# A change to a kernel

A Trainium2 kernel in raw Bass. Each change is traced through the code before it is run; then its result is given, and at the end why.

## The inputs

From the reference program:

~~~python
D_MODEL = 1024
BATCH = 1
SEQ = 2048
DEPTH = 2
DEC_BATCH = 8
DEC_SEQ = 8
PAST_LEN = 8192
PAGE_SIZE = 128
ATTN_HEADS = 8
KV_HEADS = 2
HEAD_DIM = 64
Q_PER_KV = ATTN_HEADS // KV_HEADS
ATTN_WIDTH = ATTN_HEADS * HEAD_DIM
KV_WIDTH = KV_HEADS * HEAD_DIM
WINDOW = 128
ROPE_THETA = 10000.0
HG_HEADS = 4
HG_DK = 128
HG_DV = 128
HG_KW = HG_HEADS * HG_DK
HG_VW = HG_HEADS * HG_DV
HG_CHUNK = 64
MIX_WIDTH = ATTN_WIDTH + HG_VW
IN_COLS = 2 * ATTN_WIDTH + 2 * KV_WIDTH + 2 * HG_KW + 2 * HG_VW
PLE_DIM = 256
DN_ALPHA = (2 * DEPTH) ** 0.25
DN_BETA = (8 * DEPTH) ** -0.25
NORM_EPS = 1e-5
NEG_INF = -1e30
kernel_name = 'hymba_swa_sink_hgrn2_deepnorm_decode_step'
_drawn_inputs = setup_inputs
def setup_inputs(seed: int = 0) -> dict:
    key = jax.random.key(seed)
    ks = jax.random.split(key, 20)
    cache_w = min(WINDOW, PAST_LEN)
    f32 = jnp.float32
    col_scale = jnp.concatenate([
        jnp.ones((ATTN_WIDTH + KV_WIDTH,), f32),
        jnp.full((KV_WIDTH,), DN_BETA, f32),
        jnp.ones((ATTN_WIDTH + 2 * HG_KW,), f32),
        jnp.full((HG_VW,), DN_BETA, f32),
        jnp.ones((HG_VW,), f32)])
    w_in = jax.random.normal(ks[7], (DEPTH, D_MODEL, IN_COLS), f32) * D_MODEL ** -0.5 * col_scale
    return {
        'x_prompt': jax.random.normal(ks[0], (BATCH, SEQ, D_MODEL), f32),
        'x_sample': jax.random.normal(ks[1], (DEC_BATCH, DEC_SEQ, D_MODEL), f32),
        'cache_k_win': jax.random.normal(ks[2], (DEPTH, DEC_BATCH, cache_w, KV_HEADS, HEAD_DIM), f32),
        'cache_v_win': jax.random.normal(ks[3], (DEPTH, DEC_BATCH, cache_w, KV_HEADS, HEAD_DIM), f32),
        'state_hgrn': 0.3 * jax.random.normal(ks[4], (DEPTH, DEC_BATCH, HG_HEADS, HG_DK, HG_DV), f32),
        'p_prompt': jax.random.normal(ks[5], (DEPTH, BATCH, SEQ, PLE_DIM), f32),
        'p_sample': jax.random.normal(ks[6], (DEPTH, DEC_BATCH, DEC_SEQ, PLE_DIM), f32),
        'w_in': w_in,
        'attn_sinks': 0.5 * jax.random.normal(ks[8], (DEPTH, ATTN_HEADS), f32),
        'attn_norm_g': 1.0 + 0.02 * jax.random.normal(ks[9], (DEPTH, ATTN_WIDTH), f32),
        'hg_lb_logits': 0.5 * jax.random.normal(ks[10], (DEPTH, HG_KW), f32),
        'hg_norm_g': 1.0 + 0.02 * jax.random.normal(ks[11], (DEPTH, HG_VW), f32),
        'w_out': jax.random.normal(ks[12], (DEPTH, MIX_WIDTH, D_MODEL), f32) * MIX_WIDTH ** -0.5 * DN_BETA,
        'ln_g': 1.0 + 0.02 * jax.random.normal(ks[13], (DEPTH, D_MODEL), f32),
        'ln_b': 0.02 * jax.random.normal(ks[14], (DEPTH, D_MODEL), f32),
        'w_ple_proj': jax.random.normal(ks[15], (DEPTH, PLE_DIM, D_MODEL), f32) * PLE_DIM ** -0.5,
        'w_ple_gate': jax.random.normal(ks[16], (DEPTH, D_MODEL, D_MODEL), f32) * D_MODEL ** -0.5,
    }
def setup_inputs(seed=0):
    import zlib
    import numpy as np
    out = dict(_drawn_inputs(seed))
    spreads = {}
    factors = {'attn_sinks': 8.0, 'attn_norm_g': 8.0, 'hg_norm_g': 8.0}
    for name, (base, spread) in spreads.items():
        noise = np.random.default_rng([zlib.crc32(name.encode()), seed]).standard_normal(out[name].shape)
        drawn = base * np.exp(spread * noise) if base else spread * noise
        out[name] = __import__('jax').numpy.asarray(drawn.astype(out[name].dtype))
    for name, factor in factors.items():
        out[name] = (out[name] * factor).astype(out[name].dtype)
    return out
~~~

## The kernel

This version passes the check below. Parts that the changes do not touch are left out, as marked.

~~~python
from contextlib import ExitStack
import numpy as np
import concourse.bass as bass
from concourse import mybir
F32 = mybir.dt.float32
F32R = mybir.dt.float32r
BF16 = mybir.dt.bfloat16
I32 = mybir.dt.int32
ALU = mybir.AluOpType
ACT = mybir.ActivationFunctionType
AX = mybir.AxisListType
P = 128
DEPTH = 2
D = 1024
KC = D // P
SEQ = 2048
DEC_BATCH, DEC_SEQ = 8, 8
DEC = DEC_BATCH * DEC_SEQ
NT = SEQ // P + 1
PAIRS = (NT - 1) // 2
PAST = 8192
HEADS, KV, HD = 8, 2, 64
HALF = HD // 2
# ... lines 24 to 27 left out
GW = GH * DK
A_COLS = 2 * AW + 2 * KVW
R_COLS = 4 * GW
PLE = 256
PC = PLE // P
# ... lines 33 to 38 left out
NEAR = 32
# ... lines 40 to 56 left out
class Signal:
    def __init__(self, sem, begun=0):
        self.sem, self.begun = sem, begun
    def at(self, value):
        return self.sem, value + self.begun
def following_phase(S, counts):
    return {n: Signal(signal.sem, signal.begun + counts.get(n, 0)) for n, signal in S.items()}
def wait(eng, signal, value):
    if not isinstance(value, int) or value > 0:
        eng.wait_ge(*signal.at(value))
def wait_apart(eng, passed, signal, value):
    eng.wait_ge(*signal.at(value))
    eng.sem_inc(passed.sem, 1)
# ... lines 70 to 73 left out
def semaphores(nc, ctx, names):
    return {n: Signal(ctx.enter_context(nc.semaphore(n))) for n in names.split()}
def split_products(pe, out, xh, xl, wh, wl, chunks, first, last):
    for c in chunks:
        for a, b in ((xh, wh), (xh, wl), (xl, wh)):
            mm = pe.matmul(out, a[:, c, :], b[:, c, :], start=(first and c == chunks[0] and a is xh and b is wh),
                           stop=(last and c == chunks[-1] and a is xl))
    return mm
def counted(value, names):
    return {n: value for n in names.split()}
ATTENTION_COUNTS = {
# ... lines 85 to 92 left out
    "x_in0": 16 * (PAIRS + 1), "x_in1": 16 * PAIRS}
RECURRENCE_COUNTS = {
    **counted(NT, "x_split x_high z_q z_f z_g z_v zqf_sb qf_ps act_abs act_exp act_ln qT_sb lsig_done kx_done bounds_done gap_done"),
# ... lines 96 to 100 left out
    "x_in0": 16 * (NT - 1), "x_in1": 16, "w_high": KC, "w_split": KC}
OUTPUT_COUNTS = {
    **counted(NT, "m_high m_split mix_ps p_high p_split h_sum stats_done var_done ve_done rstd_done centred scaled h_done hT_ps"),
    **counted(NT, "h_high h_low gate_ps tanh_done ple_ps blend y_done"),
# ... lines 105 to 134 stand in the diff
class RecurrenceLead:
    def __init__(self, nc, layer, dram, S, weights, raw):
        with nc.psum_tensor(f"r{layer}_Z", [P, 2048], F32) as self.Z:
            pass
        self.raw = raw
        self.layer, self.dram, self.S, self.weights = layer, dram, S, weights
        self.xh, self.xl = ([weights.beside[f"{n}{k}"] for k in range(2)] for n in ("xh", "xl"))
        self.columns = {"q": slice(0, GW), "f": slice(GW, 2 * GW), "v": slice(2 * GW, 3 * GW), "g": slice(3 * GW, 4 * GW)}
        self.banks = {"q": self.Z[:, 0:512], "f": self.Z[:, 512:1024], "g": self.Z[:, 1024:1536], "v": self.Z[:, 1536:2048]}
        self.done = {"q": S["z_q"], "f": S["z_f"], "v": S["z_v"], "g": S["z_g"]}
    def load_x(self, sp, n):
        S = self.S
        sp.dma_start(self.raw[n][:, :, :], self.dram["xT0" if self.layer == 0 else "xT1"][token_tile(n)])\
            .then_inc((S["x_in0"], S["x_in1"])[n].sem, 16)
    def split_high(self, act, n):
        S = self.S
        act.wait_ge(*(S["x_in0"], S["x_in1"])[n].at(16))
        act.activation(self.xh[n][:, :, :], self.raw[n][:, :, :], ACT.Copy).then_inc(S["x_high"].sem, 1)
    def split_low(self, pool, n):
        S = self.S
        pool.wait_ge(*S["x_high"].at(n + 1))
        pool.tensor_tensor(self.xl[n][:, :, :], self.raw[n][:, :, :], self.xh[n][:, :, :].bitcast(F32), ALU.subtract).then_inc(S["x_split"].sem, 1)
    def project(self, pe, whats, c):
        S, w = self.S, self.weights
        pe.wait_ge(*S["x_high"].at(1))
        pe.wait_ge(*S["x_split"].at(1))
# ... lines 161 to 167 left out
class OutputLead:
    def __init__(self, nc, layer, dram, S, weights, second):
        with nc.psum_tensor(f"o{layer}_MX", [P, D], F32) as self.MX:
            pass
        with ExitStack() as space:
            def sb(name, shape, dt=F32):
                return space.enter_context(nc.sbuf_tensor(f"o{layer}_" + name, shape, dt))
            self.mraw = sb("mraw", [P, KC, P])
            mh, ml = (sb(f"{n}0", [P, KC, P], F32R) for n in ("mh", "ml"))
            self.hh, self.hl = sb("hh", [P, KC, P], F32R), sb("hl", [P, KC, P], F32R)
            self.stats, self.mv, self.rstd, self.ve = sb("stats", [P, 2, 6]), sb("mv", [P, 2]), sb("rstd", [P, 1]), sb("ve", [P, 1])
            self.yT = sb("yT", [P, KC, P])
            sb("between", [P, 24])
            self.xrow, self.ln_g, self.ln_b = sb("xrow", [P, D]), sb("ln_g", [P, D]), sb("ln_b", [P, D])
            self.mh, self.ml = ([a, sb(f"{n}1", [P, KC, P], F32R)] for n, a in (("mh", mh), ("ml", ml)))
            self.hb = [sb(f"hb{k}", [P, D]) for k in range(2)]
            self.th = sb("th", [P, D])
            sb("gates", [P, 640])
            self.praw, self.ph, self.pl = sb("praw", [P, PC, P]), sb("ph", [P, PC, P], F32R), sb("pl", [P, PC, P], F32R)
        self.layer, self.dram, self.S, self.weights = layer, dram, S, weights
        raw1, high1, low1 = second
        self.raw, self.high, self.low = (self.mraw, raw1), (mh, high1), (ml, low1)
# ... lines 190 to 198 left out
    def split_high(self, act, n):
        act.wait_ge(*self.S["m_in"].at(16 * n + 16))
        act.activation(self.high[n][:, :, :], self.raw[n][:, :, :], ACT.Copy).then_inc(self.S["m_high"].sem, 1)
    def split_low(self, pool, n):
        pool.wait_ge(*self.S["m_high"].at(n + 1))
        pool.tensor_tensor(self.low[n][:, :, :], self.raw[n][:, :, :], self.high[n][:, :, :].bitcast(F32), ALU.subtract)\
            .then_inc(self.S["m_split"].sem, 1)
    def split_p_high(self, act):
        act.wait_ge(*self.S["p_in"].at(16))
        act.activation(self.ph[:, :, :], self.praw[:, :, :], ACT.Copy).then_inc(self.S["p_high"].sem, 1)
    def split_p_low(self, pool):
        pool.wait_ge(*self.S["p_high"].at(1))
        pool.tensor_tensor(self.pl[:, :, :], self.praw[:, :, :], self.ph[:, :, :].bitcast(F32), ALU.subtract)\
            .then_inc(self.S["p_split"].sem, 1)
    def mix(self, pe, c):
        S, w = self.S, self.weights
# ... lines 215 to 226 stand in the diff
            return ctx.enter_context(nc.sbuf_tensor(f"a{layer}_" + name, shape, dt))
        def ps(name, cols):
            return ctx.enter_context(nc.psum_tensor(f"a{layer}_" + name, [P, cols], F32))
        near = weights.beside
        xraw, xh, xl = ([near[f"{n}{k}"] for k in range(2)] for n in ("xraw", "xh", "xl"))
# ... lines 232 to 253 left out
        Z = ps("Z", 1536)
        SC = ps("SC", 2048)
# ... lines 256 to 259 left out
        turned = SC[:, 0:1024].rearrange("p (h c) -> p h c", h=HEADS)
# ... lines 261 to 265 left out
        @block.sync
        def _(sp):
            def load_x(j, k):
                n = 2 * j + k
                wait(sp, S["x_split"], n - 1)
                sp.dma_start(xraw[k][:, :, :], dram["xT0" if layer == 0 else "xT1"][token_tile(n)])\
                        .then_inc((S["x_in0"], S["x_in1"])[k].sem, 16)
            def store_mix(j, k):
                n = 2 * j + k
                sp.wait_ge(*S["uT_out"].at(n + 1))
                for s in range(KV):
                    for e in range(2):
# ... lines 278 to 285 stand in the diff
                sp.dma_start(to[:, :, :], table[:, :, :]).then_inc(S["tables_in"].sem, 16)
            for to, table in ((behind, dram["masks"][:, 1, 0:P]), (ahead, dram["masks"][:, 2, 0:P]),
                              (dec_rows, dram["masks"][:, 3, :])):
                sp.dma_start(to[:, :], table).then_inc(S["tables_in"].sem, 16)
            load_x(0, 1)
            load_x(1, 0)
            if layer == 0:
                given.load_masks(sp)
# ... lines 294 to 296 left out
            load_x(1, 1)
            sp.wait_ge(*S["rope_sum"].at(1))
            sp.wait_ge(*S["v_moved"].at(1))
            for b in range(DEC_BATCH):
                rows = slice(b * DEC_SEQ, (b + 1) * DEC_SEQ)
                sp.dma_start(vn[:, b, :], v[0][rows, :]).then_inc(S["vn_in"].sem, 16)
                sp.dma_start(dram["ks"][layer, b, WIN - DEC_SEQ:WIN, :], qk[rows, AW:QK]).then_inc(S["win_st"].sem, 16)
                sp.dma_start(dram["vs"][layer, b, WIN - DEC_SEQ:WIN, :], v[0][rows, :]).then_inc(S["win_st"].sem, 16)
# ... lines 305 to 322 left out
            sp.wait_ge(*S["x_split"].at(NT))
# ... lines 324 to 327 left out
            sp.wait_ge(*S["z_g"].at(NT))
# ... lines 329 to 338 left out
        @block.gpsimd
        def _(pool):
            def split_low(j, k):
                n = 2 * j + k
                pool.wait_ge(*S["x_high"].at(n + 1))
                wait(pool, S["z_g"], n - 1)
                pool.tensor_tensor(xl[k][:, :, :], xraw[k][:, :, :], xh[k][:, :, :].bitcast(F32),
                                   ALU.subtract).then_inc(S["x_split"].sem, 1)
# ... lines 347 to 352 left out
                pool.tensor_tensor(qk[:, :], by_cos[:, :], by_sin[:, :], ALU.add).then_inc(S["rope_sum"].sem, 1)
            def root(j, k):
                n = 2 * j + k
# ... lines 356 to 362 stand in the diff
            rope_sum(0, 1)
            split_low(1, 1)
            rope_sum(1, 0)
            root(0, 0)
            with pool.Fori(1, PAIRS - 1) as j:
                root(j - 1, 1)
                split_low(j + 1, 0)
                rope_sum(j, 1)
                root(j, 0)
                split_low(j + 1, 1)
# ... lines 373 to 375 left out
            split_low(j + 1, 0)
            rope_sum(j, 1)
            root(j, 0)
            lead.split_low(pool, 0)
# ... lines 380 to 384 left out
        def _(act):
            def split_high(j, k):
                n = 2 * j + k
                act.wait_ge(*(S["x_in0"], S["x_in1"])[k].at(16 * j + 16))
                wait(act, S["z_g"], n - 1)
                act.activation(xh[k][:, :, :], xraw[k][:, :, :], ACT.Copy).then_inc(S["x_high"].sem, 1)
            def gate_tanh(j, k):
                n = 2 * j + k
                act.wait_ge(*S["z_g"].at(n + 1))
                wait(act, S["gate_done"], n)
                act.activation(th[:, :], Zg, ACT.Tanh, scale=0.5).then_inc(S["tanh_done"].sem, 1)
            def copy_v(j, k):
# ... lines 397 to 399 left out
                act.activation(vz[:, :], Z[:, QK:QK + KVW], ACT.Copy).then_inc(S["v_copied"].sem, 1)
            def move_v(j, k):
# ... lines 402 to 407 left out
                act.activation(v[k][:, :], vz[:, :], ACT.Copy).then_inc(S["v_moved"].sem, 1)
            def copy_qkT(j, k):
# ... lines 410 to 417 left out
                act.activation(kT[:, k, :], qkT[:, AW:QK], ACT.Copy).then_inc(S["qkT_sb"].sem, 1)
            def exps(j, k):
                n = 2 * j + k
                own, _ = slots(k)
# ... lines 422 to 430 left out
            def copy_attnT(j, k):
# ... lines 432 to 434 left out
                act.activation(attnT[:, :, :], T[:, :], ACT.Copy).then_inc(S["attnT_done"].sem, 1)
                wait(act, S["ms_done"], n)
# ... lines 437 to 447 stand in the diff
            move_v(0, 0)
            def rest(j, k):
# ... lines 450 to 455 left out
            act.activation(kcT[:, :, :], SC[:, 1024:2048], ACT.Copy).then_inc(S["kcT_sb"].sem, 1)
            copy_qkT(0, 0)
            split_high(1, 0)
# ... lines 459 to 466 left out
            act.activation(pT_dec[:, 0:2, :], scores[:, 0:2, 0:P], ACT.Copy).then_inc(S["pT_act"].sem, 1)
            act.activation(pnT[:, :, :], SC[0:DEC_SEQ, 1024:1536], ACT.Copy).then_inc(S["pnT_sb"].sem, 1)
# ... lines 469 to 479 left out
            act.activation(mixT[0][:, :, :], T[:, :], ACT.Copy).then_inc(S["uT_out"].sem, 1)
# ... lines 481 to 508 left out
        def _(dve):
            half = [slice(0, HALF), slice(HALF, HD)]
# ... lines 511 to 589 left out
            def scale_gate(j, k):
# ... lines 591 to 594 left out
                dve.tensor_scalar(u[:, :].rearrange("p (i s d) -> p s i d", s=KV, d=HD),
                                  gate[k][:, :].rearrange("p (s i d) -> p s i d", s=KV, d=HD), rstd[:, 0:1], None,
                                  ALU.mult).then_inc(S["scaled"].sem, 1)
            def gated(j, k):
# ... lines 599 to 601 left out
                wait(dve, (S["mix_st0"], S["mix_st1"])[k], 64 * j)
                dve.tensor_tensor(mixT[k][:, :, :].rearrange("p j t -> p (j t)"),
                                  attnT[:, :, :].rearrange("p j t -> p (j t)"), T[:, :], ALU.mult)\
# ... lines 605 to 610 stand in the diff
            dve.memset(ones[:, :], 1.0)
# ... lines 612 to 620 stand in the diff
            dve.scalar_tensor_tensor(out=sides[:, 0, :], in0=ahead[:, :], scalar=0.0, in1=C["ident"][:, :],
                                     op0=ALU.is_ge, op1=ALU.add).then_inc(S["masks_done"].sem, 1)
            dve.wait_ge(*S["masks_done"].at(1))
            dve.tensor_scalar(sides[:, 1, :], sides[:, 0, :], -1.0, 1.0, ALU.mult, ALU.add).then_inc(S["masks_done"].sem, 1)
# ... lines 625 to 639 left out
            dve.tensor_tensor(so[:, :, :], T[:, 0:4 * HD].rearrange("p (h d) -> p h d", d=HD),
                              rden[:, 0:4].unsqueeze(2).to_broadcast([P, 4, HD]), ALU.mult).then_inc(S["normed"].sem, 1)
# ... lines 642 to 646 left out
            dve.tensor_scalar(ms[:, :], ssq[:, :], 4.0 / AW, 4.0 * EPS, ALU.mult, ALU.add).then_inc(S["ms_done"].sem, 1)
            dve.wait_ge(*S["rstd_done"].at(1))
            dve.scalar_tensor_tensor(out=u[:, :], in0=attn[:, :], scalar=rstd[:, 0:1], in1=gate[0][:, :],
                                     op0=ALU.mult, op1=ALU.mult).then_inc(S["scaled"].sem, 1)
# ... lines 651 to 685 left out
        def _(pe):
# ... lines 687 to 697 left out
            def z_g(j, k, part):
# ... lines 699 to 704 left out
                    mm.then_inc(S["z_g"].sem, 1)
# ... lines 706 to 728 left out
            def score(j, k):
# ... lines 730 to 732 left out
                for i in range(4):
                    for s in range(KV):
                        rows = slice(HD * s, HD * s + HD)
# ... lines 736 to 738 left out
            def transpose_probs(j, k):
                n = 2 * j + k
                pe.wait_ge(*S["exp_done"].at(KV * n + KV))
                for s in range(KV):
                    pe.wait_ge(*S["divided"].at(KV * (n - 1) + s + 1))
                    for h in range(4 * s, 4 * s + 4):
                        t = pe.transpose(turned[:, h, :], probs[:, h, :], C["ident"][:, :])
                    t.then_inc(S["pT_ps"].sem, 1)
            def values(j, k):
# ... lines 748 to 751 left out
                for i, tile in enumerate((k, 1 - k)):
                    for s in range(KV):
                        d = slice(HD * s, HD * s + HD)
                        mm = pe.matmul(T[d, :], v[tile][:, d], pT[:, i, 4 * s:4 * s + 4, :].rearrange("p h t -> p (h t)"),
                                       start=(i == 0), stop=(i == 1))
                mm.then_inc(S["pv_done"].sem, 1)
            pe.wait_ge(*S["x_split"].at(1))
            pe.wait_ge(*S["x_high"].at(1))
            for c in range(KC):
                pe.wait_ge(*S["w_split"].at(c + 1))
# ... lines 762 to 767 stand in the diff
                        mm.then_inc(sem.sem, 1)
            pe.wait_ge(*S["zeroed"].at(1))
            pe.wait_ge(*S["masks_done"].at(1))
# ... lines 771 to 778 left out
            for c in range(4):
                kv, bh = c // 2, c % 2
                rows = slice(HD * kv, HD * kv + HD)
# ... lines 782 to 804 left out
            for c in range(4):
                d = slice(HD * (c // 2), HD * (c // 2) + HD)
                for g in range(4):
                    rows = slice(32 * g, 32 * g + 32)
                    pe.matmul(T[rows, HD * c:HD * c + HD], pT_dec[:, c, rows], vc[:, 4 * (c % 2) + g, d],
                              start=(c == 0), stop=False, skip_group_check=True)
            for c in range(4):
                d = slice(HD * (c // 2), HD * (c // 2) + HD)
                for g in range(4):
                    rows = slice(32 * g, 32 * g + 32)
# ... lines 815 to 867 left out
def recurrence_phase(nc, block, layer, C, dram, S, weights, following, first_part, lead, given, prior):
    wh, wl = weights.high, weights.low
    with ExitStack() as ctx:
        def sb(name, shape, dt=F32):
            return ctx.enter_context(nc.sbuf_tensor(f"r{layer}_" + name, shape, dt))
        def ps(name, cols):
            return ctx.enter_context(nc.psum_tensor(f"r{layer}_" + name, [P, cols], F32))
# ... lines 875 to 877 left out
        xh, xl = first_part.xh, first_part.xl
# ... lines 879 to 892 left out
        rows = sb("rows", [P, GW])
        read = s_dec + [t[:, :].rearrange("p (g d) -> p g d", g=GH) for t in (khT, rows)]
        ps("Z_space", 2048)
        Z, cols, banks = first_part.Z, first_part.columns, first_part.banks
# ... lines 897 to 901 left out
        def halves(tile, h):
            w = tile.rearrange("p (n s t) -> p n s t", s=2, t=h)
            return w[:, :, 0, :], w[:, :, 1, :]
        def first(n):
# ... lines 906 to 914 left out
        def _(sp):
            def load_x(n):
                wait(sp, S["x_split"], n)
                sp.dma_start(xraw[:, :, :], dram["xT0" if layer == 0 else "xT1"][token_tile(n)]).then_inc(S["x_in0"].sem, 16)
# ... lines 919 to 933 left out
            sp.dma_start(C["gains"][:, :], dram["gains"][layer]).then_inc(S["gains_in"].sem, 16)
# ... lines 935 to 977 left out
            sp.dma_start(dram["sp"][layer].rearrange("h k v -> k h v"), state[:, :, :]).then_inc(sd_st[0].sem, 16)
            store_mix(NT - 1)
        @block.gpsimd
        def _(pool):
            def split_low(n, k):
                pool.wait_ge(*S["x_high"].at(n + 1))
                wait(pool, S["z_v"], n - 1)
                pool.tensor_tensor(xl[k][:, :, :], xraw[:, :, :], xh[k][:, :, :].bitcast(F32),
                                   ALU.subtract).then_inc(S["x_split"].sem, 1)
# ... lines 987 to 1045 left out
        def _(act):
            def split_high(n, k):
                wait(act, S["x_in0"], 16 * n)
                wait(act, S["z_v"], n - 1)
                act.activation(xh[k][:, :, :], xraw[:, :, :], ACT.Copy).then_inc(S["x_high"].sem, 1)
# ... lines 1051 to 1079 left out
            def middle(n, levels, after=lambda l: None):
# ... lines 1081 to 1088 left out
                if first(n):
                    last = G[:, :, 0:DEC].rearrange("p g (b t) -> p g b t", t=DEC_SEQ)[:, :, :, DEC_SEQ - 1]
# ... lines 1091 to 1172 left out
        def _(dve):
# ... lines 1174 to 1210 left out
            def sub_level(n, l, h):
                first, second = halves(flat(G), h)
# ... lines 1213 to 1337 left out
        def _(pe):
# ... lines 1339 to 1366 left out
            def level(n, l, h, sample=None):
# ... lines 1368 to 1372 left out
                for g in range(GH):
                    if h >= NEAR:
                        for r in range(0, P, NEAR):
                            block, q = r // (2 * h), slice(r // (2 * h) * h, r // (2 * h) * h + h)
# ... lines 1377 to 1512 left out
            lead.mix(pe, NL - 1)
            transpose_kh(n)
# ... lines 1515 to 1522 stand in the diff
            return ctx.enter_context(nc.psum_tensor(f"o{layer}_" + name, [P, D], F32))
        first = first_part
        mraw, mh, ml, praw, ph, pl, xrow, hb = first.mraw, first.mh, first.ml, first.praw, first.ph, first.pl, first.xrow, first.hb
        hh, hl, yT, th, ln_g, ln_b = first.hh, first.hl, first.yT, first.th, first.ln_g, first.ln_b
        stats, mv, rstd, ve = first.stats, first.mv, first.rstd, first.ve
        ps("MX_space")
        MX, HT, GT, PL = first_part.MX, ps("HT"), ps("GT"), ps("PL")
        stored = (S["y_st0"], S["y_st1"])
        @block.sync
        def _(sp):
# ... lines 1533 to 1544 left out
            def store_yT(n):
                if not more:
                    return
                sp.wait_ge(*S["yT_sb"].at(n + 1))
                sp.dma_start(dram["xT1"][n], yT[:, :, :]).then_inc(S["yT_st"].sem, 16)
# ... lines 1550 to 1560 left out
            with sp.Fori(1, PAIRS) as j:
                step(2 * j - 1, 1)
                load_row(2 * j + 2)
                load_p(2 * j + 2)
                store_y(2 * j, 0)
# ... lines 1566 to 1580 stand in the diff
                sp.wait_ge(*S["yT_st"].at(16 * NT))
        @block.gpsimd
        def _(pool):
            def split_m(n, k):
                pool.wait_ge(*S["m_high"].at(n + 1))
                wait(pool, S["mix_ps"], n - 1)
                pool.tensor_tensor(ml[k][:, :, :], mraw[:, :, :], mh[k][:, :, :].bitcast(F32), ALU.subtract)\
                    .then_inc(S["m_split"].sem, 1)
            def split_p(n):
                pool.wait_ge(*S["p_high"].at(n + 1))
                wait(pool, S["ple_ps"], n)
                pool.tensor_tensor(pl[:, :, :], praw[:, :, :], ph[:, :, :].bitcast(F32), ALU.subtract)\
                    .then_inc(S["p_split"].sem, 1)
            def root(n):
                wait(pool, S["centred"], n)
                wait_apart(pool, S["pool_passed"], S["var_done"], n + 1)
                pool.tensor_scalar(ve[:, :], mv[:, 1:2], 1.0, EPS, ALU.mult, ALU.add).then_inc(S["ve_done"].sem, 1)
                pool.wait_ge(*S["ve_done"].at(n + 1))
                pool.tensor_tensor(rstd[:, :], ve[:, :], C["neg_half"][:, 0:1], ALU.pow).then_inc(S["rstd_done"].sem, 1)
            def affine(n, k):
                pool.wait_ge(*S["centred"].at(n + 1))
                pool.tensor_tensor(hb[k][:, :], hb[k][:, :], ln_g[:, :], ALU.mult).then_inc(S["scaled"].sem, 1)
# ... lines 1603 to 1606 left out
            pool.wait_ge(*prior["mix_st2"].at(16 * NT))
            pool.wait_ge(*prior["sd_st0"].at(80))
# ... lines 1609 to 1624 left out
        def _(act):
# ... lines 1626 to 1629 left out
            def split_p(n):
                act.wait_ge(*S["p_in"].at(16 * n + 16))
                wait(act, S["ple_ps"], n)
                act.activation(ph[:, :, :], praw[:, :, :], ACT.Copy).then_inc(S["p_high"].sem, 1)
            def high_h(n):
                act.wait_ge(*S["hT_ps"].at(n + 1))
                wait(act, S["gate_ps"], n)
                act.activation(hh[:, :, :], HT[:, :], ACT.Copy).then_inc(S["h_high"].sem, 1)
            def gate_tanh(n):
                act.wait_ge(*S["gate_ps"].at(n + 1))
                wait(act, S["y_done"], n)
                act.activation(th[:, :], GT[:, :], ACT.Tanh, scale=0.5).then_inc(S["tanh_done"].sem, 1)
            def copy_yT(n):
                if not more:
                    return
                act.wait_ge(*S["yT_ps"].at(n + 1))
                wait(act, S["yT_st"], 16 * n)
                act.activation(yT[:, :, :], HT[:, :], ACT.Copy).then_inc(S["yT_sb"].sem, 1)
# ... lines 1648 to 1652 left out
            def step(n, split=None):
                high_h(n)
                if split is not None:
                    split_m(*split)
# ... lines 1657 to 1664 left out
            with act.Fori(1, PAIRS) as j:
                step(2 * j, (2 * j + 2, 0))
                high_h(2 * j + 1)
                with act.If(j < PAIRS - 1):
                    split_m(2 * j + 3, 1)
                copy_yT(2 * j)
# ... lines 1671 to 1679 stand in the diff
                dve.wait_ge(*S["mix_ps"].at(n + 1))
                dve.wait_ge(*S["row_in"].at(16 * n + 16))
                if more:
                    wait(dve, S["yT_ps"], n - 1)
                wait(dve, stored[k], 16 * (n // 2) if isinstance(n, int) else 8 * (n - k))
                dve.scalar_tensor_tensor(out=hb[k][:, :], in0=xrow[:, :], scalar=ALPHA, in1=MX[:, :],
                                         op0=ALU.mult, op1=ALU.add).then_inc(S["h_sum"].sem, 1)
# ... lines 1687 to 1694 left out
                dve.tensor_scalar(hb[k][:, :], hb[k][:, :], mv[:, 0:1], rstd[:, 0:1], ALU.subtract, ALU.mult)\
                    .then_inc(S["centred"].sem, 1)
            def low_h(n):
                dve.wait_ge(*S["h_high"].at(n + 1))
                wait(dve, S["gate_ps"], n)
# ... lines 1700 to 1702 left out
            def embed(n, k):
                dve.wait_ge(*S["tanh_done"].at(n + 1))
                dve.wait_ge(*S["ple_ps"].at(n + 1))
                dve.scalar_tensor_tensor(out=th[:, :], in0=th[:, :], scalar=1.0, in1=PL[:, :], op0=ALU.add,
                                         op1=ALU.mult).then_inc(S["blend"].sem, 1)
                dve.wait_ge(*S["blend"].at(n + 1))
                dve.scalar_tensor_tensor(out=hb[k][:, :], in0=th[:, :], scalar=0.5, in1=hb[k][:, :],
                                         op0=ALU.mult, op1=ALU.add).then_inc(S["y_done"].sem, 1)
            norm(0, 0)
            for c in range(KC, KC + 4):
                weights.remainder(dve, S, c)
            low_h(0)
            for c in range(KC + 4, weights.chunks):
                weights.remainder(dve, S, c)
# ... lines 1717 to 1721 left out
            embed(0, 0)
            step(1, 1)
            with dve.Fori(1, PAIRS) as j:
# ... lines 1725 to 1737 stand in the diff
            halves = (slice(0, 512), slice(512, 1024))
            def mix(n, half, k, high=None, low=None):
                if half == 0:
# ... lines 1741 to 1747 stand in the diff
                pe.wait_ge(*S["h_done"].at(n + 1))
                if more:
                    wait(pe, S["yT_sb"], n - 1)
                else:
                    wait(pe, S["h_low"], n)
                for c in range(KC):
                    t = pe.transpose(HT[:, c * P:(c + 1) * P], hb[k][:, c * P:(c + 1) * P], C["ident"][:, :])
                t.then_inc(S["hT_ps"].sem, 1)
            def gate(n):
                pe.wait_ge(*S["h_high"].at(n + 1))
# ... lines 1758 to 1771 stand in the diff
                    return
                pe.wait_ge(*S["y_done"].at(n + 1))
                pe.wait_ge(*S["h_low"].at(n + 2)) if not (isinstance(n, int) and n == NT - 1) else wait(pe, S["yT_sb"], n)
                for c in range(KC):
                    t = pe.transpose(HT[:, c * P:(c + 1) * P], hb[k][:, c * P:(c + 1) * P], C["ident"][:, :])
                t.then_inc(S["yT_ps"].sem, 1)
# ... lines 1778 to 1785 left out
            for half in range(2):
                mix(1, half, 1, first.high[1], first.low[1])
            turn_h(0, 0)
            pe.wait_ge(*S["h_high"].at(1))
            pe.wait_ge(*S["h_low"].at(1))
# ... lines 1791 to 1797 stand in the diff
            ple(0)
            step(1, 1)
            with pe.Fori(1, PAIRS) as j:
# ... lines 1801 to 1808 left out
class Constants:
    def __init__(self, C, dram, S, sb):
        self.C, self.dram, self.S = C, dram, S
        self.logits, self.top, self.e = sb("logits", [P, DEPTH, GH]), sb("c_top", [P, GH]), sb("c_e", [P, DEPTH, GH])
        self.total, self.inverse, self.lb = sb("total", [P, GH]), sb("inverse", [P, GH]), sb("lb", [P, GH])
        self.rest, self.first = sb("rest", [P, GH]), sb("first", [P, GH])
        self.bounds, self.none = sb("bounds", [P, DEPTH, 2, GH]), sb("none", [P, DEPTH, GH])
        self.done = 0
    def load(self, act):
        C, dram, S = self.C, self.dram, self.S
        act.dma_start(C["ident"][:, :], dram["ident"][:, :]).then_inc(S["const_in"].sem, 16)
        act.dma_start(C["sinks"][:, :, :], dram["sinks"][:, :, :]).then_inc(S["const_in"].sem, 16)
        act.dma_start(self.logits[:, :, :], dram["logits"][:, :, :]).then_inc(S["const_in"].sem, 16)
    def load_masks(self, sp):
        C, dram, S = self.C, self.dram, self.S
        sp.dma_start(C["batch_rows"][:, :], dram["batch_rows"][:, :]).then_inc(S["gains_in"].sem, 16)
        for r in range(0, P, NEAR):
            rows = slice(r, r + NEAR)
            sp.dma_start(C["near"][rows, :, :], dram["levels"][rows, -len(NEAR_LEVELS):, r // 2:(r + NEAR) // 2])\
                .then_inc(S["gains_in"].sem, 16)
            sp.dma_start(C["diagonal"][rows, :], dram["diagonal"][rows, rows]).then_inc(S["gains_in"].sem, 16)
# ... lines 1830 to 1833 left out
    def prepare(self, dve):
        C = self.C
# ... lines 1836 to 1846 left out
    def limits(self, dve):
        dve.wait_ge(*self.S["const_exp"].at(1))
        e, total, first, lb, rest = self.e, self.total, self.first, self.lb, self.rest
# ... lines 1850 to 1864 left out
    def logarithms(self, act):
        act.wait_ge(*self.S["const_dve"].at(3 + (DEPTH - 1) + DEPTH + 1 + (DEPTH - 1) + 3 + 2 * (DEPTH - 1) + 5 * DEPTH))
# ... lines 1867 to 1872 left out
def program(nc, dram):
    with ExitStack() as ctx:
        def sb(name, shape, dt=F32):
            return ctx.enter_context(nc.sbuf_tensor(name, shape, dt))
        S = semaphores(nc, ctx, SEMAPHORES)
        C = dict(
# ... lines 1879 to 1883 left out
        given = Constants(C, dram, S, sb)
        arrived = [ctx.enter_context(nc.semaphore(f"w_arrived{c}")) for c in range(2 * KC + PC)]
# ... lines 1886 to 1891 left out
        x_parts = [(f"{n}{k}", [P, KC, P], F32R) for n in ("xh", "xl") for k in range(2)]
# ... lines 1893 to 1895 left out
        attention = Weights(nc, "w_attn", KC, A_COLS, arrived, count(1),
                            lambda dram, layer, c: dram["w_in"][layer, c, :, 0:A_COLS],
                            beside=x_parts + x_whole + caches + p_tiles)
        recurrence = Weights(nc, "w_rec", KC, R_COLS, arrived, count(2),
                             lambda dram, layer, c: dram["w_in"][layer, c, :, A_COLS:A_COLS + R_COLS], beside=x_parts)
        with ExitStack() as space:
# ... lines 1902 to 1921 stand in the diff
    inv = np.exp(exponent.astype(np.float64)).astype(np.float32)
    position = (np.arange(NT)[None, :] * P + r[:, None]).astype(np.float32)
# ... lines 1924 to 1935 left out
    for i, h in enumerate(LEVELS):
# ... lines 1937 to 1941 left out
def layout(x_prompt, x_sample, cache_k_win, cache_v_win, state_hgrn, p_prompt, p_sample, w_in, attn_sinks,
           attn_norm_g, hg_lb_logits, hg_norm_g, w_out, ln_g, ln_b, w_ple_proj, w_ple_gate):
    def tiles(prompt, sample):
        lead, cols = prompt.shape[:-2], prompt.shape[-1]
        pad = np.zeros(lead + (P - DEC, cols), prompt.dtype)
        rows = np.concatenate([prompt, sample.reshape(lead + (DEC, cols)), pad], axis=-2)
# ... lines 1948 to 1958 left out
    return dict(
# ... lines 1960 to 1963 left out
        gains=np.concatenate([attn_norm_g, hg_norm_g], 1).reshape(DEPTH, KC, P).swapaxes(1, 2),
# ... lines 1965 to 1977 left out
    for k, shape in OUTPUTS.items():
        tensors[k] = nc.dram_tensor("dram_" + k, shape, F32, kind="ExternalOutput").ap()
    for k, shape in SCRATCH.items():
# ... lines 1981 to 1990 left out
~~~

## The check

Each version is built for the chip and then run in the instruction-level simulator with its race detector on. The run must end, and the outputs must be finite and agree with the reference within bounds. A version can fail by a data race, a semaphore race, a deadlock, NaN or inf, wrong values, a read of memory that it has not written, or a refusal by the build. The simulator fills memory that was never written with NaN and refuses most reads of bytes that still belong to an earlier tile. The race detector takes semaphore waits and drains, with what follows from them, as order. Queue order serves between TensorE's matmuls and transposes, except in the row-tile case below; on another engine it does not order a compute instruction's write after an earlier compute instruction's read, whatever the distance. It also counts as data races, when nothing orders them, two engines on one PSUM bank and 32-partition quadrant, reads included; two matmuls from different row tiles of one tiling mode into one bank and quadrant; and two Pool instructions in which different Q7 cores both read or both write the same 16 partitions, the cores being counted from each operand's start partition. A wait on an engine's compute instruction covers its earlier compute instructions. Most reads of SBUF or PSUM bytes last written under another tensor's name are refused, padding included.

## Change 1, to the kernel above

~~~diff
--- before.py
+++ after.py
@@ -105,30 +105,51 @@
     **counted(16 * NT, "m_in row_in p_in"), "ln_in": 32, "y_st0": 16 * (PAIRS + 1), "y_st1": 16 * PAIRS,
     **counted(2 * KC + PC, "w_high w_split"), **counted(NT, "yT_ps yT_sb"), "yT_st": 16 * NT}
 class Weights:
-    def __init__(self, nc, name, chunks, cols, arrived, counts, rows, gain=lambda c: None, beside=()):
+    def __init__(self, nc, name, chunks, cols, arrived, counts, rows, gain=lambda c: None, beside=(), apart=0):
         shape = [P, chunks, cols]
+        self.chunks, self.arrived, self.counts, self.rows, self.gain = chunks, arrived, counts, rows, gain
+        self.apart = apart
+        if apart:
+            self.sections = []
+            with ExitStack() as space:
+                for k, size in enumerate((apart, chunks - apart)):
+                    shape = [P, size, cols]
+                    with nc.sbuf_tensor(f"{name}_whole{k}", shape, F32) as whole:
+                        pass
+                    self.sections.append((whole, *(space.enter_context(nc.sbuf_tensor(f"{name}_{n}{k}", shape, F32R))
+                                                   for n in ("low", "high"))))
+            return
         with nc.sbuf_tensor(name + "_whole", shape, F32) as self.whole:
             pass
         with ExitStack() as space:
             self.low = space.enter_context(nc.sbuf_tensor(name + "_low", shape, F32R))
             self.high = space.enter_context(nc.sbuf_tensor(name + "_high", shape, F32R))
             self.beside = {n: space.enter_context(nc.sbuf_tensor(name + "_" + n, shape, dt)) for n, shape, dt in beside}
-        self.chunks, self.arrived, self.counts, self.rows, self.gain = chunks, arrived, counts, rows, gain
+    def of(self, c):
+        if not self.apart:
+            return self.whole[:, c, :], self.low[:, c, :], self.high[:, c, :]
+        section, c = (self.sections[0], c) if c < self.apart else (self.sections[1], c - self.apart)
+        return [t[:, c, :] for t in section]
+    def parts(self, first, last):
+        (_, low, high), start = (self.sections[0], 0) if last <= self.apart else (self.sections[1], self.apart)
+        return high[:, first - start:last - start, :], low[:, first - start:last - start, :]
     def load(self, sp, dram, layer, first, last):
         for c in range(first, last):
-            sp.dma_start(self.whole[:, c, :], self.rows(dram, layer, c)).then_inc(self.arrived[c], 16)
+            sp.dma_start(self.of(c)[0], self.rows(dram, layer, c)).then_inc(self.arrived[c], 16)
     def round(self, act, S, layer, c):
         act.wait_ge(self.arrived[c], self.counts(c, layer))
-        act.activation(self.high[:, c, :], self.whole[:, c, :], ACT.Copy,
+        whole, _, high = self.of(c)
+        act.activation(high, whole, ACT.Copy,
                        scale=1.0 if self.gain(c) is None else self.gain(c)).then_inc(S["w_high"].sem, 1)
     def remainder(self, eng, S, c):
-        whole, high = self.whole[:, c, :], self.high[:, c, :].bitcast(F32)
+        whole, low, high = self.of(c)
+        high = high.bitcast(F32)
         split = S["w_split"].sem
         eng.wait_ge(*S["w_high"].at(c + 1))
         if self.gain(c) is None:
-            eng.tensor_tensor(self.low[:, c, :], whole, high, ALU.subtract).then_inc(split, 1)
+            eng.tensor_tensor(low, whole, high, ALU.subtract).then_inc(split, 1)
         else:
-            eng.scalar_tensor_tensor(out=self.low[:, c, :], in0=whole, scalar=self.gain(c), in1=high, op0=ALU.mult,
+            eng.scalar_tensor_tensor(out=low, in0=whole, scalar=self.gain(c), in1=high, op0=ALU.mult,
                                      op1=ALU.subtract).then_inc(split, 1)
     def ready(self, pe, S, c):
         pe.wait_ge(*S["w_split"].at(c + 1))
@@ -215,12 +236,32 @@
         pe.wait_ge(*S["m_high"].at(1))
         pe.wait_ge(*S["m_split"].at(1))
         w.ready(pe, S, c)
+        high, low = w.parts(0, KC)
         for half in (slice(0, 512), slice(512, 1024)):
-            mm = split_products(pe, self.MX[:, half], self.high[0], self.low[0], w.high[:, :, half], w.low[:, :, half], (c,), c == 0,
-                                c == KC - 1)
+            mm = split_products(pe, self.MX[:, half], self.high[0], self.low[0], high[:, :, half], low[:, :, half], (c,),
+                                c == 0, c == KC - 1)
         if c == KC - 1:
             mm.then_inc(S["mix_ps"].sem, 1)
-def attention_phase(nc, block, layer, C, dram, S, weights, following, lead, given):
+class AttentionLead:
+    def __init__(self, layer, dram, S, weights):
+        self.layer, self.dram, self.S, self.weights = layer, dram, S, weights
+        self.xh, self.xl = weights.beside["xh0"], weights.beside["xl0"]
+    def load(self, sp, first, last):
+        self.weights.load(sp, self.dram, self.layer, first, last)
+    def round(self, act, first, last):
+        for c in range(first, last):
+            self.weights.round(act, self.S, self.layer, c)
+    def remainder(self, dve, first, last):
+        for c in range(first, last):
+            self.weights.remainder(dve, self.S, c)
+    def split_high(self, act, turned):
+        act.activation(self.xh[:, :, :].rearrange("p c t -> p (c t)"), turned[:, :], ACT.Copy).then_inc(self.S["x_high"].sem, 1)
+    def split_low(self, dve, turned):
+        dve.wait_ge(*self.S["x_high"].at(1))
+        dve.tensor_tensor(self.xl[:, :, :].rearrange("p c t -> p (c t)"), turned[:, :],
+                          self.xh[:, :, :].bitcast(F32).rearrange("p c t -> p (c t)"), ALU.subtract)\
+            .then_inc(self.S["x_split"].sem, 1)
+def attention_phase(nc, block, layer, C, dram, S, weights, following, lead, given, prior):
     wh, wl = weights.high, weights.low
     with ExitStack() as ctx:
         def sb(name, shape, dt=F32):
@@ -278,8 +319,8 @@
                         of, to = slice(HD * s, HD * s + HD), slice(HD * e, HD * e + HD)
                         sp.dma_start(dram["mixT"][n - 1, to, 2 * s:2 * s + 2, :], mixT[k][of, e::2, :])\
                             .then_inc((S["mix_st0"], S["mix_st1"])[k].sem, 16)
-            load_x(0, 0)
             if layer == 0:
+                load_x(0, 0)
                 weights.load(sp, dram, 0, 0, KC)
             sp.dma_start(kc[:, :, :], dram["cache_k"][layer].rearrange("b w d -> w b d")).then_inc(S["kc_in"].sem, 16)
             for to, table in ((cos, dram["cos"]), (sin, dram["sin"]), (nsin, dram["nsin"])):
@@ -356,7 +397,8 @@
                 wait(pool, S["scaled"], n)
                 pool.wait_ge(*S["ms_done"].at(n + 1))
                 pool.tensor_tensor(rstd[:, :], ms[:, :], C["neg_half"][:, 0:1], ALU.pow).then_inc(S["rstd_done"].sem, 1)
-            split_low(0, 0)
+            if layer == 0:
+                split_low(0, 0)
             split_low(0, 1)
             rope_sum(0, 0)
             split_low(1, 0)
@@ -437,11 +479,10 @@
                 act.activation(squared[:, :, :], T[:, :], ACT.Square).then_inc(S["squared"].sem, 1)
             if layer == 0:
                 given.load(act)
-            split_high(0, 0)
-            if layer == 0:
+                split_high(0, 0)
                 given.exponents(act)
-            for c in range(KC):
-                weights.round(act, S, layer, c)
+                for c in range(KC):
+                    weights.round(act, S, layer, c)
             split_high(0, 1)
             gate_tanh(0, 0)
             copy_v(0, 0)
@@ -605,6 +646,10 @@
                     .then_inc(S["uT_out"].sem, 1)
             if layer == 0:
                 given.prepare(dve)
+            else:
+                dve.wait_ge(*prior["y_st0"].at(16 * (PAIRS + 1)))
+                dve.wait_ge(*prior["y_st1"].at(16 * PAIRS))
+                dve.wait_ge(*prior["yT_st"].at(16 * NT))
             dve.tensor_scalar(nsink[:, :], C["sinks"][:, layer, :], -1.0, None, ALU.mult).then_inc(S["sink_done"].sem, 1)
             dve.wait_ge(*S["sink_done"].at(1))
             dve.memset(never[:, :], NEG)
@@ -612,9 +657,9 @@
             dve.memset(kT[:, 1, :], 0.0)
             dve.memset(attn[:, :], 0.0)
             dve.memset(v[1][:, :], 0.0).then_inc(S["zeroed"].sem, 1)
-            for c in range(KC):
-                weights.remainder(dve, S, c)
             if layer == 0:
+                for c in range(KC):
+                    weights.remainder(dve, S, c)
                 given.limits(dve)
             dve.wait_ge(*S["tables_in"].at(96))
             dve.tensor_copy(dec_mask[:, :], dec_rows[:, :])
@@ -762,6 +807,8 @@
                 for out, columns, sem in ((Z[:, 512:768], slice(AW, QK + KVW), S["z_kv"]),
                                           (Z[:, 0:512], slice(0, AW), S["z_q"]),
                                           (Zg, slice(QK + KVW, A_COLS), S["z_g"])):
+                    if layer > 0 and sem is S["z_g"] and c == 0:
+                        pe.wait_ge(*prior["yT_sb"].at(NT))
                     mm = split_products(pe, out, xh[0], xl[0], wh[:, :, columns], wl[:, :, columns], (c,), c == 0,
                                         c == KC - 1)
                     if c == KC - 1:
@@ -1515,8 +1562,7 @@
             output_and_update(n)
             lead.mix(pe, NL)
             transpose_u(n)
-def output_phase(nc, block, layer, C, dram, S, weights, following, first_part, prior):
-    wh, wl = weights.high, weights.low
+def output_phase(nc, block, layer, C, dram, S, weights, lead, first_part, prior):
     more = layer < DEPTH - 1
     with ExitStack() as ctx:
         def ps(name):
@@ -1566,15 +1612,16 @@
                 with sp.If(j < PAIRS - 1):
                     load_m(2 * j + 3)
                 store_yT(2 * j - 1)
+            if more:
+                sp.wait_ge(*S["mix_ps"].at(NT))
+                lead.load(sp, 0, 4)
             store_y(NT - 2, 1)
             store_yT(NT - 3)
+            if more:
+                lead.load(sp, 4, KC)
             store_yT(NT - 2)
             store_y(NT - 1, 0)
             store_yT(NT - 1)
-            if more:
-                sp.wait_ge(*S["gate_ps"].at(NT))
-                sp.wait_ge(*S["ple_ps"].at(NT))
-                following.load(sp, dram, layer + 1, 0, following.chunks)
             sp.wait_ge(*S["y_st0"].at(16 * (PAIRS + 1)))
             sp.wait_ge(*S["y_st1"].at(16 * PAIRS))
             if more:
@@ -1671,9 +1718,21 @@
                 gate_tanh(2 * j + 1)
                 split_p(2 * j + 2)
             high_h(NT - 1)
+            if more:
+                act.wait_ge(*S["mix_ps"].at(NT))
+                lead.round(act, 0, 4)
             copy_yT(NT - 2)
             gate_tanh(NT - 1)
+            if more:
+                act.wait_ge(*S["ple_ps"].at(NT))
+                lead.round(act, 4, 5)
+                act.wait_ge(*S["yT_ps"].at(NT))
+                lead.split_high(act, HT)
+                lead.round(act, 5, 6)
+                act.wait_ge(*lead.S["x_split"].at(1))
             copy_yT(NT - 1)
+            if more:
+                lead.round(act, 6, KC)
         @block.vector
         def _(dve):
             def norm(n, k):
@@ -1725,13 +1784,21 @@
                 step(2 * j, 0)
                 step(2 * j + 1, 1)
             low_h(NT - 1)
+            if more:
+                lead.remainder(dve, 0, 4)
             embed(NT - 1, 0)
+            if more:
+                lead.remainder(dve, 4, 5)
+                lead.split_low(dve, HT)
+                lead.remainder(dve, 5, KC)
         @block.tensor
         def _(pe):
-            def product(out, high, low, at, chunks):
+            mixing, gating, embedding = (weights.parts(*chunks) for chunks in ((0, KC), (KC, 2 * KC), (2 * KC, 2 * KC + PC)))
+            def product(out, high, low, parts, chunks):
+                wh, wl = parts
                 for c in range(chunks):
                     for a, b in ((high, wh), (high, wl), (low, wh)):
-                        w = b[:, at + c, out[1]]
+                        w = b[:, c, out[1]]
                         mm = pe.matmul(out[0][:, out[1]], a[:, c, :], w, start=(c == 0 and a is high and b is wh),
                                        stop=(c == chunks - 1 and a is low))
                 return mm
@@ -1741,7 +1808,7 @@
                     pe.wait_ge(*S["m_high"].at(n + 1))
                     pe.wait_ge(*S["m_split"].at(n + 1))
                     wait(pe, S["h_sum"], n)
-                mm = product((MX, halves[half]), high or mh[k], low or ml[k], 0, KC)
+                mm = product((MX, halves[half]), high or mh[k], low or ml[k], mixing, KC)
                 if half == 1:
                     mm.then_inc(S["mix_ps"].sem, 1)
             def turn_h(n, k):
@@ -1758,14 +1825,14 @@
                 pe.wait_ge(*S["h_low"].at(n + 1))
                 wait(pe, S["tanh_done"], n)
                 for half in halves:
-                    mm = product((GT, half), hh, hl, KC, KC)
+                    mm = product((GT, half), hh, hl, gating, KC)
                 mm.then_inc(S["gate_ps"].sem, 1)
             def ple(n):
                 pe.wait_ge(*S["p_high"].at(n + 1))
                 pe.wait_ge(*S["p_split"].at(n + 1))
                 wait(pe, S["blend"], n)
                 for half in halves:
-                    mm = product((PL, half), ph, pl, 2 * KC, PC)
+                    mm = product((PL, half), ph, pl, embedding, PC)
                 mm.then_inc(S["ple_ps"].sem, 1)
             def turn_y(n, k):
                 if not more:
@@ -1791,7 +1858,7 @@
             for c in range(KC):
                 pe.wait_ge(*S["w_split"].at(KC + c + 1))
                 for half in halves:
-                    mm = split_products(pe, GT[:, half], hh, hl, wh[:, KC:2 * KC, half], wl[:, KC:2 * KC, half], (c,),
+                    mm = split_products(pe, GT[:, half], hh, hl, gating[0][:, :, half], gating[1][:, :, half], (c,),
                                         c == 0, c == KC - 1)
             mm.then_inc(S["gate_ps"].sem, 1)
             pe.wait_ge(*S["w_split"].at(weights.chunks))
@@ -1902,20 +1969,23 @@
             space.enter_context(nc.sbuf_tensor("w_rec_and_xh", [P, 2 * KC * R_COLS + 2 * KC * P], F32))
             raw = [space.enter_context(nc.sbuf_tensor(f"w_rec_raw{k}", [P, KC, P], F32)) for k in range(2)]
         output = Weights(nc, "w_out", 2 * KC + PC, D, arrived, count(3), output_rows,
-                         lambda c: C["gains"][:, c:c + 1] if c < KC else None)
+                         lambda c: C["gains"][:, c:c + 1] if c < KC else None, apart=KC)
         second = (raw[1], recurrence.beside["xh1"], recurrence.beside["xl1"])
         sb("weights_space", [P, 2 * (2 * KC + PC) * D])
         S = following_phase(S, {"gains_in": 9 * 16})
-        for layer in range(DEPTH):
-            with nc.Block() as block:
+        S_out = S
+        with nc.Block() as block:
+            for layer in range(DEPTH):
                 S_rec = following_phase(S, ATTENTION_COUNTS)
-                S_out = following_phase(S_rec, RECURRENCE_COUNTS)
+                prior, S_out = S_out, following_phase(S_rec, RECURRENCE_COUNTS)
+                S_next = following_phase(S_out, {**OUTPUT_COUNTS, "x_in0": -16})
                 lead_rec = RecurrenceLead(nc, layer, dram, S_rec, recurrence, raw)
                 lead_out = OutputLead(nc, layer, dram, S_out, output, second)
-                attention_phase(nc, block, layer, C, dram, S, attention, recurrence, lead_rec, given)
+                lead_attn = AttentionLead(layer + 1, dram, S_next, attention)
+                attention_phase(nc, block, layer, C, dram, S, attention, recurrence, lead_rec, given, prior)
                 recurrence_phase(nc, block, layer, C, dram, S_rec, recurrence, output, lead_rec, lead_out, given, S)
-                output_phase(nc, block, layer, C, dram, S_out, output, attention, lead_out, S_rec)
-                S = following_phase(S_out, OUTPUT_COUNTS)
+                output_phase(nc, block, layer, C, dram, S_out, output, lead_attn, lead_out, S_rec)
+                S = S_next
 def shape_constants():
     r = np.arange(P)
     exponent = np.float32(-np.log(10000.0)) * np.arange(HALF, dtype=np.float32) * np.float32(2.0) / np.float32(HD)
~~~

### Trace

1. Hunks in order.
 - `Weights`: new `apart`, two sections of whole/low/high; `of(c)`, `parts`.
 - `mix`: takes `w.parts(0, KC)`.
 - `AttentionLead`: new; loads, rounds and splits layer+1's weights and tile 0 from PSUM `HT`.
 - Attention sync/Pool/ACT/DVE: for layer 1, tile 0's load and split and the weight rounding go away; DVE gains waits on `prior` `y_st0`, `y_st1`, `yT_st`.
 - Attention PE: wait on `prior["yT_sb"]` before Zg.
 - Output sync: loads moved up after `mix_ps`; the `gate_ps` and `ple_ps` waits go.
 - Output ACT/DVE: the lead work is interleaved at the tail.
 - Output PE: `product` takes a part.
 - `program`: `apart=KC`, one Block for both layers, `x_in0: -16`.

2. Byte map, offsets within the weights space. A section 0 tensor is 8·1024·4 = 32768 B: low0 (sharing with whole0) 0..32768, high0 32768..65536. Section 1 has 10 chunks, 40960 B: low1 65536..106496, high1 106496..147456. The total is 147456, equal to `weights_space`. Attention (`A_COLS` = 1280, 5120 B a chunk): low/whole 0..40960, high 40960..81920, xh0 81920, xh1 86016, xl0 90112, xl1 94208..98304, then the rest of `beside`.

3. Does the new layout of the output weights disturb the recurrence's tail? Recurrence low is 0..65536, high 65536..131072, then xh0, xh1, xl0, xl1 to 147456. `second` uses xh1 (135168) and xl1 (143360). In the old layout high began at 73728, so chunk 15 sat at 135168; now it is 106496 + 7·4096 = 135168. Section 1's high is end-aligned exactly as before, so what overlaps xh/xl is unchanged. The bytes that moved lie in recurrence low or high, and each chunk of both serves every projection column. The sync lines that gate those loads are left out; no guess is made. The old loads and rounds also covered both low and high bytes.

4. Slices: `parts(KC, 2*KC)` gives section 1 rows 0..8, `parts(2*KC, 2*KC+PC)` rows 8..10, and `parts(0, KC)` takes section 0. `product` drops `at`; `b is wh` compares with the same local object. Start and stop flags still fall once per half. Indexing is consistent.

5. Early loads. `sp.wait_ge(*S["mix_ps"].at(NT))`, then chunks 0..4 write 0..20480, and 4..8 write 20480..40960. Both lie in section 0 (below 65536), read last by mix. ACT's `round(act, 0, 4)` writes 40960..61440, also section 0, behind its own `mix_ps` wait. Chunk 4's high is 61440..66560, reaching into low1 by 1024 B: does gate still read it? ACT first waits `ple_ps` at 17. The omitted PE step is assumed to issue gate ahead of ple, as its tile 0 does; in any case `gate_tanh(NT - 1)` has already waited `gate_ps` at 17. Both readers are therefore finished.

6. xh0 and xl0 lie in low1 (81920, 90112). `split_high` follows ACT's `ple_ps` wait; DVE's `split_low` waits `x_high` at 1. Both are ordered after the gate products.

7. `HT` banks. MX holds banks 0-1, HT 2-3. ACT reads HT after `yT_ps` 17; DVE reads it after `x_high` 1; ACT's second read, `copy_yT(NT - 1)`, stands behind `act.wait_ge(*lead.S["x_split"].at(1))`. Thus ACT and DVE never read HT together. The Trainium skill's PSUM page says two reading engines on one bank and quadrant also collide, so that wait is needed, and it is there. In the next layer PE writes Z[:, 512:768] and Z[:, 0:512] first (banks 1 and 0); MX's last reader is `h_sum`, which `h_done` covers. Zg waits `yT_sb` at NT, the final HT read. SC (bank 3 up) comes later on PE. GT and PL readers precede `y_done`, which `turn_y(NT-1)` waits on.

8. Is DVE's subtraction legal? One input is PSUM, one SBUF, the output SBUF F32R; at most one PSUM tensor input is allowed. It passes. Tile identity: `token_tile` is left out, but `mixT[n - 1]` and the 64-row decode tile at attention n = 0 agree with output tile 16 being the decode tile.

9. Deadlock at the tail, NT = 17. Sync leaves its loop with `store_yT(13)`, waits mix 17, loads four chunks, then `store_y(15)`, `store_yT(14)` (needs `copy_yT(14)`, the loop's last line on ACT). ACT: `high_h(16)`, rounds 0..3, `copy_yT(15)`, `gate_tanh(16)`, ple, round 4, `yT_ps` 17. DVE: `low_h(16)`, remainders 0..3, `embed(16)` after tanh. `turn_y(15)` needs `h_low` 17, already issued before DVE's remainders. `turn_y(16)` needs `yT_sb` 16 from `copy_yT(15)` and `y_done` 17 from `embed(16)`. DVE remainder 4 needs round 4, which needs ple 17, in turn only blend 16. `x_split` 1 then frees `copy_yT(16)`, whose `yT_st` 256 is met by `store_yT(15)`. No cycle appears.

10. With the barrier between layers gone, what stops attention buffers from overwriting output buffers still being stored? Sync finishes its waits on `y_st0`, `y_st1`, `yT_st` at full counts before its attention DMAs; DVE carries the same waits. ACT's first attention act is `split_high(0, 1)`, which waits `x_in1` 16 from a DMA issued after them. Pool's `split_low(0, 1)` waits `x_high` 2, after that. PE writes only PSUM. The dropped `ple_ps` wait on sync returns through `yT_st` 272: `copy_yT(16)` follows ACT's `ple_ps` wait. xT1 reads also follow `yT_st`.

11. Counters. Layer 1 issues one fewer `x_in0` DMA; with begun lowered by 16, `split_high(1, 0)` waits at(32), meaning its first 16. `RECURRENCE` then starts from 16·(PAIRS+1) − 16 = 128, eight DMAs, right. `x_high` and `x_split` still total 17. Could Pool's `x_split` come ahead of DVE's? It needs `x_high` 2, which ACT gives only after passing `x_split` 1. `w_high`/`w_split` add KC as before; new `w_split` increments come after `low_h(16)`, hence after PE's earlier waits. `arrived[c]` keeps its order of uses.

12. For layer 1, `more` is false, so the lead for layer 2 is built but never called. Layer 0's `prior` is never read, being guarded by `layer > 0` or the `else`.

13. Weighing: the riskiest new access is the double read of HT beside the early Zg product, ordered by `lead.S["x_split"].at(1)` and `prior["yT_sb"].at(NT)`; next is the chunk 4 high write, behind `ple_ps`. No fault was found; the remaining doubt lies in left-out recurrence loads and in-flight stores that the old barrier covered. The version is expected to pass.

Verdict before the run: it passes the check (chance of passing: 81 in 100).

### Result

The version passed the check. It also gave the right result on a Trainium2 chip.

## Why change 1 passed

A near version failed with a data race:

~~~text
PsumBankConflict: PSUM bank conflict (core 0): DVE READ(o0_HT) and the earlier Activation READ(o0_HT) both use PSUM bank 2, partitions 0-31, and nothing orders them: the earlier instruction is Activation instruction #959 and engine DVE is only synchronized with Activation instructions through #958.
Prior Instruction I-9528 : ACT Activation wait:S[yT_st]>=256 out=[dt.float32@o0_yT_set:[[1024, 128], [1, 1024]]] in=[dt.float32@o0_HT_set:[[1024, 128], [1, 1024]], 0, 1, 0] func=ActivationFunctionType.Copy  update:S[yT_sb]++1
[cut]
~~~

From that version to this one:

~~~diff
--- before.py
+++ after.py
@@ -803,6 +803,4 @@
             pe.wait_ge(*S["x_split"].at(1))
             pe.wait_ge(*S["x_high"].at(1))
-            if layer > 0:
-                pe.wait_ge(*prior["yT_sb"].at(NT))
             for c in range(KC):
                 pe.wait_ge(*S["w_split"].at(c + 1))
@@ -810,4 +808,6 @@
                                           (Z[:, 0:512], slice(0, AW), S["z_q"]),
                                           (Zg, slice(QK + KVW, A_COLS), S["z_g"])):
+                    if layer > 0 and sem is S["z_g"] and c == 0:
+                        pe.wait_ge(*prior["yT_sb"].at(NT))
                     mm = split_products(pe, out, xh[0], xl[0], wh[:, :, columns], wl[:, :, columns], (c,), c == 0,
                                         c == KC - 1)
@@ -1729,7 +1729,9 @@
                 act.wait_ge(*S["yT_ps"].at(NT))
                 lead.split_high(act, HT)
+                lead.round(act, 5, 6)
+                act.wait_ge(*lead.S["x_split"].at(1))
             copy_yT(NT - 1)
             if more:
-                lead.round(act, 5, KC)
+                lead.round(act, 6, KC)
         @block.vector
         def _(dve):
~~~

The riskiest place is the tail of layer 0's output phase, where two engines read the last `HT` tile: ACT in `lead.split_high(act, HT)` and `copy_yT(NT - 1)`, DVE in `lead.split_low(dve, HT)`.

DVE's wait `dve.wait_ge(*self.S["x_high"].at(1))` orders it after ACT's first read only. ACT's second read is held by `act.wait_ge(*lead.S["x_split"].at(1))`, which DVE's subtraction raises. The reads therefore run ACT, DVE, ACT.

The near version lacked that wait, so `copy_yT(NT - 1)` followed `split_high` at once. Its message names an ACT Copy from `o0_HT` with `S[yT_st]>=256`, which is `copy_yT(16)`, and says DVE is synchronized with ACT only through #958 while the copy is #959. #958 is then likely `split_high`. The DVE instruction is named only as a read of `o0_HT`; `split_low` is the likely one.

The deciding rule, that two engines reading one bank and quadrant collide, stands in the message; the Trainium skill's PSUM page says the same of the hardware, reads against reads included. The added wait closes no cycle: `split_low` needs `x_high` 1 and remainders whose rounds ACT has already issued. The near version on a chip: not run.

The trace in hindsight. The forecast was right. Step 7 decided it: it found the two `HT` readers and the `x_split` wait between ACT's reads, the pair the near version's message shows.

Step 9 is false twice. "the loop's last line on ACT": the loop goes on after `copy_yT(2 * j)` with `gate_tanh(2 * j + 1)` and ends with `split_p(2 * j + 2)`. "in turn only blend 16": `ple(16)` also waits for `p_high` 17 and `p_split` 17. Neither opens a cycle.

Step 3 rested on left-out load lines, step 8 on the unprinted `token_tile`. Step 5 assumed a gate-before-ple order but did not need it, since `gate_tanh(NT - 1)` itself waits `gate_ps` 17. The pass settles for the checker the doubts about recurrence loads and the removed barrier.

To carry over. When a change gives a PSUM tile a second reading engine, check the order in both directions: the new reader against the old engine's earlier reads, and that engine's later reads against the new reader, since two reads of one bank and quadrant also collide.
